# A change to a kernel

A Trainium2 kernel in Tile for eight cores. Each change is traced through the code before it is run; then its result is given, and at the end why.

## The inputs

From the reference program:

~~~python
D_MODEL = 2048
BATCH = 1
SEQ = 512
DEPTH = 1
CHUNK = 64
D_MIX = D_MODEL
SB_HEADS = 8
SB_HEAD_DIM = 128
SB_WIDTH = SB_HEADS * SB_HEAD_DIM
SB_BLOCK = 128
SG_GROUPS = 8
SG_WIDTH = D_MIX - SB_WIDTH
SG_GROUP_DIM = SG_WIDTH // SG_GROUPS
SG_BLOCK = 128
IN_WIDTH = 3 * SB_WIDTH + 2 * SG_WIDTH
PEER_HEADS = 8
PEER_N_KEYS = 128
PEER_N_EXPERTS = PEER_N_KEYS * PEER_N_KEYS
PEER_KEY_DIM = 128
PEER_TOPK = 16
PEER_TOKEN_BLOCK = 128
RMS_EPS = 1e-6
kernel_name = 'hybrid_stickbreak_gmlp_peer'
_drawn_inputs = setup_float32
def setup_float32(seed: int = 0) -> dict:
    key = jax.random.key(0)
    ks = jax.random.split(key, 16)
    f32 = jnp.float32
    nrm = lambda k, shape, scale: jax.random.normal(k, shape, f32) * scale
    gain = lambda k, shape: 1.0 + 0.02 * jax.random.normal(k, shape, f32)
    return {
        'x': jax.random.normal(ks[0], (BATCH, SEQ, D_MODEL), f32),
        'norm_mix': gain(ks[1], (DEPTH, D_MODEL)),
        'w_in': nrm(ks[2], (DEPTH, D_MODEL, IN_WIDTH), D_MODEL ** -0.5),
        'q_norm': gain(ks[3], (DEPTH, SB_HEAD_DIM)),
        'k_norm': gain(ks[4], (DEPTH, SB_HEAD_DIM)),
        'sg_norm': gain(ks[5], (DEPTH, SG_GROUPS, SG_GROUP_DIM)),
        'sg_w': nrm(ks[6], (DEPTH, SG_GROUPS, SG_BLOCK, SG_BLOCK), SG_BLOCK ** -0.5),
        'sg_b': 1.0 + 0.1 * jax.random.normal(ks[7], (DEPTH, SG_GROUPS, SG_BLOCK), f32),
        'out_norm_sb': gain(ks[8], (DEPTH, SB_WIDTH)),
        'out_norm_sg': gain(ks[9], (DEPTH, SG_WIDTH)),
        'w_out': nrm(ks[10], (DEPTH, D_MIX, D_MODEL), D_MIX ** -0.5),
        'norm_ffn': gain(ks[11], (DEPTH, D_MODEL)),
        'peer_w_query': nrm(ks[12], (DEPTH, D_MODEL, PEER_HEADS * 2 * PEER_KEY_DIM), D_MODEL ** -0.5),
        'peer_sub_keys': nrm(ks[13], (DEPTH, 2, PEER_N_KEYS, PEER_KEY_DIM), PEER_KEY_DIM ** -0.5),
        'peer_u': nrm(ks[14], (DEPTH, PEER_N_EXPERTS, D_MODEL), D_MODEL ** -0.5),
        'peer_v': nrm(ks[15], (DEPTH, PEER_N_EXPERTS, D_MODEL), PEER_HEADS ** -0.5),
    }
def setup_float32(seed=0):
    import zlib
    import numpy as np
    out = dict(_drawn_inputs(seed))
    spreads = {}
    factors = {'q_norm': 5.451,
     'k_norm': 5.368,
     'sg_norm': 4.2,
     'out_norm_sb': 3.449,
     'out_norm_sg': 3.451,
     'norm_ffn': 3.034}
    for name, (base, spread) in spreads.items():
        noise = np.random.default_rng([zlib.crc32(name.encode()), seed]).standard_normal(out[name].shape)
        drawn = base * np.exp(spread * noise) if base else spread * noise
        out[name] = __import__('jax').numpy.asarray(drawn.astype(out[name].dtype))
    for name, factor in factors.items():
        out[name] = (out[name] * factor).astype(out[name].dtype)
    return out
def setup_inputs():
    return {k: jnp.asarray(v).astype(jnp.bfloat16) for k, v in setup_float32(0).items()}
~~~

## The kernel

This version passes the check below. Parts that the changes do not touch are left out, as marked.

~~~python
from contextlib import ExitStack
import concourse.bass as bass
from concourse import mybir
from concourse.masks import make_identity
BF = mybir.dt.bfloat16
F32 = mybir.dt.float32
U32 = mybir.dt.uint32
AF = mybir.ActivationFunctionType
ALU = mybir.AluOpType
AX = mybir.AxisListType
GROUPS = [list(range(8))]
EPS = 1e-6
NEG = -3.0e38
KB = 1024
ET = mybir.EngineType
def input_shard_spec():
    s = ("core_a", "core_b", "hbm")
    return {
        "w_out": (None, None, s),
        "peer_w_query": (None, None, s),
        "peer_u": (None, s, None),
        "peer_v": (None, s, None),
        "sg_w": (None, s, None, None),
        "sg_b": (None, s, None),
        "sg_norm": (None, s, None),
        "out_norm_sb": (None, s),
        "out_norm_sg": (None, s),
        "norm_ffn": (None, s),
    }
def kernel(tc, ins, outs):
    nc = tc.nc
    out = outs[0]
    with ExitStack() as es:
        const = es.enter_context(tc.sbuf_pool(name="const", bufs=1))
        uvp = es.enter_context(tc.sbuf_pool(name="uvp", bufs=20))
        ph = es.enter_context(tc.sbuf_pool(name="ph", bufs=1))
        small = es.enter_context(tc.sbuf_pool(name="small", bufs=1))
        psb = es.enter_context(tc.psum_pool(name="psb", bufs=5))
        pst = es.enter_context(tc.psum_pool(name="pst", bufs=1))
        psu = es.enter_context(tc.psum_pool(name="psu", bufs=2))
        es.enter_context(tc.manual_schedule(engines={ET.PE, ET.DVE, ET.Activation}))
        def big(name):
            return psb.tile([128, 512], F32, name=name, tag="big")
        def tpb(name):
            return pst.tile([128, 1024], BF, name=name, tag="tp")
        def tpf(name):
            return pst.tile([128, 512], F32, name=name, tag="tp")
        def utp(name):
            return psu.tile([128, 1024], BF, name=name, tag="utp")
        def sm(shape, name, dt=F32):
            return small.tile(shape, dt, name=name, tag=name)
        pid = nc.sync.partition_id()
        xt = []
        for t in range(4):
            x_t = ph.tile([128, 2048], BF, name=f"x{t}", offset=t * 4 * KB)
            nc.sync.dma_start(out=x_t[:], in_=ins["x"][0, t * 128:(t + 1) * 128, :])
            xt.append(x_t)
        prow = const.tile([16, 128], BF, name="prow")
        prowq = const.tile([2, 128], BF, name="prowq")
        prows = const.tile([3, 128], BF, name="prows")
# ... lines 61 to 63 left out
        for c in range(4):
            w_c = ph.tile([128, 4, 640], BF, name=f"win{c}", offset=40 * KB + c * 5 * KB)
            win.append(w_c)
        def load_w(cols):
            for c in range(4):
                for s in cols:
                    src = wn[0, c * 512:(c + 1) * 512, bass.ds(pid * 128 + s * 1024, 128)]
                    nc.sync.dma_start(out=win[c][:, :, s * 128:(s + 1) * 128],
                                      in_=src.rearrange("(k p) c -> p k c", p=128))
        load_w((0,))
        nc.sync.dma_start(out=prowq[0:1, :], in_=ins["q_norm"][:, :])
        nc.sync.dma_start(out=prowq[1:2, :], in_=ins["k_norm"][:, :])
        load_w((1, 4, 3, 2))
        nc.sync.dma_start(out=prows[0:1, :], in_=ins["sg_norm"][0, :, :])
        nc.sync.dma_start(out=prows[1:2, :], in_=ins["out_norm_sb"][:, :])
        nc.sync.dma_start(out=prows[2:3, :], in_=ins["out_norm_sg"][:, :])
        nfrow = const.tile([1, 256], BF, name="nfrow")
        nc.sync.dma_start(out=nfrow[:], in_=ins["norm_ffn"][:, :])
        sgb = const.tile([1, 128], BF, name="sgb")
        nc.sync.dma_start(out=sgb[:], in_=ins["sg_b"][0, :, :])
        sgw = const.tile([128, 128], BF, name="sgw")
        nc.sync.dma_start(out=sgw[:], in_=ins["sg_w"][0, 0, :, :])
        skey = const.tile([128, 2, 128], BF, name="skey")
        nc.sync.dma_start(out=skey[:], in_=ins["peer_sub_keys"][0].rearrange("s n k -> n s k"))
        x_own = const.tile([128, 4, 256], BF, name="x_own")
        nc.sync.dma_start(out=x_own[:], in_=ins["x"][0, :, bass.ds(pid * 256, 256)].rearrange("(t p) c -> p t c", p=128))
        def load_u(g):
            us = uvp.tile([128, 2048], BF, name="us", tag="uv")
            nc.sync.dma_start(out=us[:], in_=ins["peer_u"][0, g * 128:(g + 1) * 128, :])
            return us
        zsel = const.tile([128, 15], F32, name="zsel")
        nc.vector.memset(zsel[:], 0.0)
        nc.vector.memset(zsel[:, 7:8], 1.0)
        omask = const.tile([128, 8], F32, name="omask")
        nc.sync.dma_start(out=omask[:], in_=zsel[:, bass.ds(pid, 8)])
        ident = const.tile([128, 128], BF, name="ident")
        make_identity(nc, ident[:])
        identf = const.tile([128, 128], F32, name="identf")
        make_identity(nc, identf[:])
        ones = const.tile([128, 128], BF, name="ones")
        nc.gpsimd.memset(ones[:], 1.0)
        onesf = const.tile([128, 128], F32, name="onesf")
        nc.gpsimd.memset(onesf[:], 1.0)
        negones = const.tile([128, 128], BF, name="negones")
        nc.gpsimd.memset(negones[:], -1.0)
        negtri = const.tile([128, 128], BF, name="negtri")
        nc.gpsimd.affine_select(out=negtri[:], in_=negones[:], pattern=[[-1, 128]], compare_op=ALU.is_ge,
                                fill=0.0, base=0, channel_multiplier=1)
        strict = const.tile([128, 128], F32, name="strict")
        nc.gpsimd.affine_select(out=strict[:], in_=onesf[:], pattern=[[1, 128]], compare_op=ALU.is_gt,
                                fill=0.0, base=0, channel_multiplier=-1)
        zeros = const.tile([128, 128], BF, name="zeros")
        nc.gpsimd.memset(zeros[:], 0.0)
        maskneg = const.tile([128, 128], BF, name="maskneg")
        nc.gpsimd.affine_select(out=maskneg[:], in_=zeros[:], pattern=[[1, 128]], compare_op=ALU.is_gt,
                                fill=-30000.0, base=0, channel_multiplier=-1)
        eps = const.tile([128, 1], F32, name="eps")
        nc.gpsimd.memset(eps[:], EPS)
        iota = const.tile([128, 128, 16], BF, name="iota")
        nc.gpsimd.iota(iota[:], pattern=[[1, 128], [0, 16]], base=0, channel_multiplier=0,
                       allow_small_or_imprecise_dtypes=True)
        iota16 = const.tile([128, 16, 64], BF, name="iota16")
        nc.gpsimd.iota(iota16[:], pattern=[[1, 16], [0, 64]], base=0, channel_multiplier=0,
                       allow_small_or_imprecise_dtypes=True)
        nc.scalar.preload_act_table_set("natural_log_exp_and_others")
        def rstd_act(dst, src, scale):
            nc.scalar.activation(dst, src, AF.Ln, scale=scale, bias=eps[:, 0:1])
            nc.scalar.activation(dst, dst, AF.Exp, scale=-0.5)
        def hilo(pay, src, o=512, n=4):
            nc.vector.tensor_copy(pay[:, o:o + n], src)
            nc.vector.tensor_tensor(out=pay[:, o + n:o + 2 * n], in0=src, in1=pay[:, o:o + n], op=ALU.subtract)
        def sumhilo(dst, allv, o=512, n=4):
            v = allv[:, :, o:o + 2 * n].rearrange("p r (h t) -> p t h r", h=2)
            nc.vector.tensor_reduce(out=dst, in_=v, axis=AX.XY, op=ALU.add)
        gp = tpb("gp")
        nc.tensor.transpose(gp[:, 0:16], prow[0:16, :], ident[0:16, 0:16])
        gmix = const.tile([128, 16], F32, name="gmix")
        nc.vector.tensor_copy(gmix[:], gp[:, 0:16])
        ssx = sm([128, 8], "ssx")
        rsx = sm([128, 4], "rsx")
        junk = ph.tile([128, 1024], BF, name="junk", offset=20 * KB)
        junk2 = ph.tile([128, 1024], BF, name="junk2", offset=22 * KB)
        def xsq(t):
            nc.scalar.activation(junk[:], xt[t][:, 0:1024], AF.Square, accum_out=ssx[:, t:t + 1])
            nc.vector.scalar_tensor_tensor(out=junk2[:], in0=xt[t][:, 1024:2048], scalar=1.0,
                                           in1=xt[t][:, 1024:2048], op0=ALU.mult, op1=ALU.mult,
                                           accum_out=ssx[:, 4 + t:5 + t])
        hT = ph.tile([128, 16, 512], BF, name="hT", offset=24 * KB)
        xsq(0)
        for pr in range(2):
            for k4 in range(4):
                tp = psb.tile([128, 1024], BF, name=f"xT{pr}{k4}", tag="big") if k4 % 2 else utp(f"xT{pr}{k4}")
                for h in range(2):
                    for k in range(4):
                        kt = k4 * 4 + k
                        nc.tensor.transpose(tp[:, k * 256 + h * 128:k * 256 + h * 128 + 128],
                                            xt[2 * pr + h][:, kt * 128:(kt + 1) * 128], ident[:])
                for k in range(4):
                    kt = k4 * 4 + k
                    dst = hT[:, kt, pr * 256:(pr + 1) * 256]
                    if kt % 16 in (0, 2, 4, 5, 7, 9, 11, 13, 15):
                        nc.vector.tensor_scalar(out=dst, in0=tp[:, k * 256:(k + 1) * 256],
                                                scalar1=gmix[:, kt:kt + 1], scalar2=None, op0=ALU.mult)
                    else:
                        nc.scalar.activation(dst, tp[:, k * 256:(k + 1) * 256], AF.Copy, scale=gmix[:, kt:kt + 1])
            if pr == 0:
                xsq(1)
        xsq(2)
        xsq(3)
        nc.vector.tensor_tensor(out=rsx[:], in0=ssx[:, 0:4], in1=ssx[:, 4:8], op=ALU.add)
        rstd_act(rsx[:], rsx[:], 1.0 / 2048)
        def bcast_rows(dst, col, n, pool, name):
            p = tpf(name + "P")
            for t in range(n):
                dg = pool(f"{name}dg{t}")
                nc.vector.tensor_scalar(out=dg[:], in0=identf[:], scalar1=col[:, t:t + 1], scalar2=None, op0=ALU.mult)
                nc.tensor.matmul(p[:, t * 128:(t + 1) * 128], onesf[:], dg[:], start=True, stop=True)
            nc.vector.tensor_copy(dst, p[:, 0:n * 128])
        ut = []
        ust = [load_u(g) for g in range(16)]
        fills = [0, None]
        def fill(n, act_share=(1, 3)):
            for _ in range(n):
                i = fills[0]
                if i >= 32:
                    return
                g, hf = i // 2, i % 2
                if hf == 0:
                    ut.append(uvp.tile([128, 16, 128], BF, name="ut", tag="uv"))
                tp = utp(f"ut{g}{hf}")
                for k in range(8):
                    kt = hf * 8 + k
                    nc.tensor.transpose(tp[:, k * 128:(k + 1) * 128], ust[g][:, kt * 128:(kt + 1) * 128], ident[:])
                dst = ut[g][:, hf * 8:(hf + 1) * 8, :].rearrange("p k e -> p (k e)")
                if i % 5 in act_share:
                    nc.scalar.copy(dst, tp[:])
                else:
                    nc.vector.tensor_copy(dst, tp[:])
                fills[0] += 1
        def wcol(kt, s, n=1):
            return win[kt // 4][:, kt % 4, s * 128:(s + n) * 128]
        with tc.sbuf_pool(name="att", bufs=1) as att:
            def projT(s_, name):
                p = big(name)
                for kt in range(16):
                    nc.tensor.matmul(p[:], wcol(kt, s_), hT[:, kt, :], start=kt == 0, stop=kt == 15)
                return p
            def projt(s_, name, ts=(0, 1, 2, 3), p=None):
                p = p or big(name)
                for t in ts:
                    for kt in range(16):
                        nc.tensor.matmul(p[:, t * 128:(t + 1) * 128], hT[:, kt, t * 128:(t + 1) * 128], wcol(kt, s_),
                                         start=kt == 0, stop=kt == 15)
                return p
            qP = projT(0, "qP")
            gpq = utp("gpq")
            nc.tensor.transpose(gpq[:, 0:2], prowq[0:2, :], ident[0:2, 0:2])
            gqk = const.tile([128, 2], F32, name="gqk")
            nc.vector.tensor_copy(gqk[:], gpq[:, 0:2])
            nc.vector.tensor_scalar(out=gqk[:, 0:1], in0=gqk[:, 0:1], scalar1=128.0 ** -0.5, scalar2=None, op0=ALU.mult)
            rbx = ph.tile([128, 512], F32, name="rbx", offset=17 * KB)
            bcast_rows(rbx[:], rsx, 4, lambda nm: att.tile([128, 128], F32, name=nm, tag="dgx", bufs=2), "rbx")
            kP = projT(1, "kP")
            def qk1(src, name):
                qx = ph.tile([128, 512], F32, name=name + "x", offset=12 * KB)
                nc.vector.tensor_tensor(out=qx[:], in0=src[:], in1=rbx[:], op=ALU.mult)
                sq = att.tile([128, 512], BF, name=name + "sq")
                nc.scalar.activation(sq[:], qx[:], AF.Square)
                ms = tpf(name + "ms")
                nc.tensor.matmul(ms[:], ones[:], sq[:], start=True, stop=True)
                return qx, ms
            def qk2(qx, ms, gain, name):
                rs = att.tile([128, 512], F32, name="qkrs", bufs=2)
                rstd_act(rs[:], ms[:], 1.0 / 128)
                dst = att.tile([128, 512], F32, name=name + "n")
                nc.vector.scalar_tensor_tensor(out=dst[:], in0=qx[:], scalar=gain, in1=rs[:],
                                               op0=ALU.mult, op1=ALU.mult)
                return dst
            qx, qms = qk1(qP, "q")
            kx = ph.tile([128, 512], F32, name="kx", offset=14 * KB)
            nc.vector.tensor_tensor(out=kx[:], in0=kP[:], in1=rbx[:], op=ALU.mult)
            qn = qk2(qx, qms, gqk[:, 0:1], "q")
            ksq = att.tile([128, 512], BF, name="ksq")
# ... lines 247 to 254 left out
            z2 = psu.tile([128, 512], F32, name="z2", tag="utp")
# ... lines 256 to 272 left out
            def nabs(i):
                z_, n, _ = grp[i]
                ab[i] = ph.tile([128, n], F32, name=f"ab{i}", offset=i * 2 * KB)
                nc.scalar.activation(ab[i][:], z_[:, 0:n], AF.Abs)
                nc.scalar.activation(ab[i][:], ab[i][:], AF.Exp, scale=-1.0)
                nc.scalar.activation(ab[i][:], ab[i][:], AF.Ln, bias=1.0)
            def spl_(i):
                z_, n, diag = grp[i]
                f = ph.tile([128, n], F32, name=f"sp{i}", offset=6 * KB + i * 2 * KB)
                nc.vector.scalar_tensor_tensor(out=f[:], in0=z_[:, 0:n], scalar=0.0, in1=ab[i][:],
                                               op0=ALU.max, op1=ALU.add)
                for a, b in diag:
                    nc.vector.tensor_tensor(out=f[:, a:b], in0=f[:, a:b], in1=strict[:], op=ALU.mult)
                sph[i] = att.tile([128, n], BF, name=f"sph{i}")
                spl[i] = att.tile([128, n], BF, name=f"spl{i}")
                nc.vector.tensor_copy(sph[i][:], f[:])
                nc.vector.tensor_tensor(out=spl[i][:], in0=f[:], in1=sph[i][:], op=ALU.subtract)
            nabs(0)
            nabs(1)
            spl_(0)
            nabs(2)
            spl_(1)
            spl_(2)
            hv = [[sph[1][:, 0:512], spl[1][:, 0:512]], [sph[0][:, 0:384], spl[0][:, 0:384]],
                  [sph[2][:, 0:256], spl[2][:, 0:256]], [sph[0][:, 384:512], spl[0][:, 384:512]]]
            gains = const.tile([128, 3], F32, name="gains")
            nc.vector.tensor_copy(gains[:], gp2[:, 0:3])
            sgwT = const.tile([128, 128], BF, name="sgwT")
            nc.vector.tensor_copy(sgwT[:], gp2[:, 128:256])
            nc.vector.memset(sgwT[64:128, 0:64], 0.0)
            skT = const.tile([128, 2, 128], F32, name="skT")
# ... lines 304 to 306 left out
            nc.tensor.matmul(bBp[:, 128:384], ones[0:1, :], nfrow[0:1, :], start=True, stop=True)
            bB = const.tile([128, 384], F32, name="bB")
            nc.vector.tensor_copy(bB[:], bBp[:, 0:384])
            us_ = ph.tile([128, 512], F32, name="us_", offset=20 * KB)
            nc.vector.tensor_tensor(out=us_[:], in0=uP[:], in1=rbx[:], op=ALU.mult)
            vg = att.tile([128, 512], F32, name="vg")
            for t in range(4):
                nc.scalar.activation(vg[:, t * 128:(t + 1) * 128], gP[:, t * 128:(t + 1) * 128], AF.Gelu,
                                     scale=rsx[:, t:t + 1])
            uT = att.tile([128, 512], BF, name="uT")
            nc.scalar.activation(uT[:], us_[:], AF.Gelu)
            ssv = sm([128, 4], "ssv")
            vsq = ph.tile([128, 512], F32, name="vsq", offset=22 * KB)
            nc.vector.tensor_tensor(out=vsq[:], in0=vg[:], in1=vg[:], op=ALU.mult)
            nc.vector.tensor_reduce(out=ssv[:], in_=vsq[:].rearrange("p (t c) -> p t c", t=4), axis=AX.X, op=ALU.add)
            rsv = sm([128, 4], "rsv")
            rstd_act(rsv[:], ssv[:], 1.0 / 128)
            wj = [None] * 4
            for j in (3, 2, 1, 0):
                n = 512 - 128 * j
# ... lines 327 to 334 left out
                wj[j] = att.tile([128, n], BF, name=f"w{j}")
                nc.scalar.activation(wj[j][:], z_[:, 0:n], AF.Exp)
            vb = att.tile([128, 4, 128], BF, name="vb")
            nc.vector.tensor_tensor(out=vb[:], in0=vg[:].rearrange("p (t c) -> p t c", t=4),
                                    in1=rsv[:].unsqueeze(2).to_broadcast([128, 4, 128]), op=ALU.mult)
            mP = big("mP")
            for t in range(4):
                nc.tensor.matmul(mP[:, t * 128:(t + 1) * 128], vb[:, t, :], sgwT[:], start=True, stop=True)
            vv = att.tile([128, 512], BF, name="vv")
# ... lines 344 to 349 left out
            ysg = att.tile([128, 512], F32, name="ysg")
            nc.vector.scalar_tensor_tensor(out=ysg[:].rearrange("p (t c) -> p t c", t=4),
                                           in0=mP[:].rearrange("p (t c) -> p t c", t=4), scalar=gains[:, 0:1],
                                           in1=bB[:, 0:128].unsqueeze(1).to_broadcast([128, 4, 128]),
                                           op0=ALU.mult, op1=ALU.add)
            nc.vector.tensor_tensor(out=ysg[:], in0=ysg[:], in1=uT[:], op=ALU.mult)
            def send_y(src, gain, name):
                pay = att.tile([128, 520], BF, name=name + "pay")
                sq = att.tile([128, 512], BF, name=name + "ysq")
                nc.scalar.activation(sq[:], src, AF.Square)
                nc.vector.tensor_scalar(out=pay[:, 0:512], in0=src, scalar1=gain, scalar2=None, op0=ALU.mult)
                sp = tpf(name + "ss")
                for t in range(4):
                    nc.tensor.matmul(sp[:, t:t + 1], sq[:, t * 128:(t + 1) * 128], ones[:, 0:1], start=True, stop=True)
                hilo(pay, sp[:, 0:4])
                return pay
            pay_sg = send_y(ysg[:], gains[:, 2:3], "sg")
            pay_sb = send_y(yP[:], gains[:, 1:2], "sb")
            ysg_all = ph.tile([128, 8, 520], BF, name="sgall", offset=60 * KB)
            ysb_all = ph.tile([128, 8, 520], BF, name="sball", offset=69 * KB)
            with tc.collective(replica_groups=GROUPS, shared_outs=[ysg_all[:], ysb_all[:]], sems=2) as cc:
                i0 = cc.remote_dma_broadcast_einops(ysg_all[:], pay_sg[:], remote_sem=cc.sems[0], repeat="R p f -> S p R f")
                i1 = cc.remote_dma_broadcast_einops(ysb_all[:], pay_sb[:], remote_sem=cc.sems[1], repeat="R p f -> S p R f")
                cc.wait_inc(cc.sems[0], i0, acquire=[ysg_all[:]])
                cc.wait_inc(cc.sems[1], i1, acquire=[ysb_all[:]])
            fill(8)
            wo = ph.tile([128, 16, 256], BF, name="wo", offset=40 * KB)
            nc.sync.dma_start(out=wo[:], in_=ins["w_out"][0].rearrange("(k p) c -> p k c", p=128))
            wq = ph.tile([128, 16, 256], BF, name="wq", offset=48 * KB)
            nc.sync.dma_start(out=wq[:], in_=ins["peer_w_query"][0].rearrange("(k p) c -> p k c", p=128))
            def ystat(allv, name):
                rs = sm([128, 4], name)
                sumhilo(rs[:], allv)
                rstd_act(rs[:], rs[:], 1.0 / 1024)
                return rs
            rs_sg = ystat(ysg_all, "rssg")
            xP = []
            x1t = ph.tile([128, 4, 256], F32, name="x1t", offset=24 * KB)
            for t in range(4):
                p = big(f"xP{t}")
                xP.append(p)
                for r in range(8):
                    nc.tensor.matmul(p[:, 0:256], ysg_all[:, r, t * 128:(t + 1) * 128], wo[:, 8 + r, :],
                                     start=r == 0, stop=r == 7)
                nc.vector.scalar_tensor_tensor(out=x1t[:, t, :], in0=p[:, 0:256], scalar=rs_sg[:, t:t + 1],
                                               in1=x_own[:, t, :], op0=ALU.mult, op1=ALU.add)
            fill(3)
            rs_sb = ystat(ysb_all, "rssb")
            x1 = const.tile([128, 4, 256], BF, name="x1")
            ss2 = sm([128, 4], "ss2")
            xgs = [None] * 4
            def x1_mm(t):
                p = xP[t]
                for r in range(8):
                    nc.tensor.matmul(p[:, 256:512], ysb_all[:, r, t * 128:(t + 1) * 128], wo[:, r, :],
                                     start=r == 0, stop=r == 7)
            def x1_el(t):
                x1f = ph.tile([128, 256], F32, name=f"x1f{t}", offset=28 * KB + t * KB)
                nc.vector.scalar_tensor_tensor(out=x1f[:], in0=xP[t][:, 256:512], scalar=rs_sb[:, t:t + 1],
                                               in1=x1t[:, t, :], op0=ALU.mult, op1=ALU.add)
                xg = ph.tile([128, 256], BF, name=f"xg{t}", offset=32 * KB + t * 512)
                nc.vector.tensor_tensor(out=xg[:], in0=x1f[:], in1=bB[:, 128:384], op=ALU.mult)
                xgs[t] = xg
                jk = ph.tile([128, 256], BF, name=f"jk{t}", offset=34 * KB + t * 512)
                nc.scalar.activation(jk[:], x1f[:], AF.Square, accum_out=ss2[:, t:t + 1])
                nc.scalar.copy(x1[:, t, :], x1f[:])
            h2p = [tpb("h2p0"), utp("h2p1")]
            h2pay = []
            def x1_tr(t):
                hf, i = t // 2, t % 2
                for j in range(2):
                    nc.tensor.transpose(h2p[hf][:, j * 256 + i * 128:j * 256 + (i + 1) * 128],
                                        xgs[t][:, j * 128:(j + 1) * 128], ident[:])
            def x1_pay(hf):
                pay = ph.tile([128, 516], BF, name=f"h2pay{hf}", offset=36 * KB + hf * 2 * KB)
                hilo(pay, ss2[:, 2 * hf:2 * hf + 2], 512, 2)
                nc.vector.tensor_copy(pay[:, 0:512], h2p[hf][:, 0:512])
                h2pay.append(pay)
            x1_mm(0)
            x1_el(0)
# ... lines 430 to 441 left out
            h2 = [ph.tile([128, 8, 516], BF, name=f"h2{hf}", offset=hf * 8256) for hf in range(2)]
            with tc.collective(replica_groups=GROUPS, shared_outs=[h[:] for h in h2], sems=2) as cc:
                inc = [cc.remote_dma_broadcast_einops(h2[hf][:], h2pay[hf][:], remote_sem=cc.sems[hf],
                                                      repeat="R p f -> S p R f") for hf in range(2)]
                for hf in range(2):
                    cc.wait_inc(cc.sems[hf], inc[hf], acquire=[h2[hf][:]])
            fill(7)
        kts = [(r, j) for r in range(8) for j in range(2)]
        h2s = ph.tile([128, 16, 512], BF, name="h2s", offset=60 * KB)
        with tc.sbuf_pool(name="gb", bufs=1) as gb:
            qa = [big("qa0"), big("qa1")]
            rs2 = sm([128, 4], "rs2")
            def h2stat(hf):
                hs = slice(2 * hf, 2 * hf + 2)
                sumhilo(rs2[:, hs], h2[hf], 512, 2)
                rstd_act(rs2[:, hs], rs2[:, hs], 1.0 / 2048)
                rb = gb.tile([128, 256], BF, name=f"rb{hf}")
                return hs, rb
            def qmm(hf, m):
                for i, (r, j) in enumerate(kts):
                    nc.tensor.matmul(qa[m][:, hf * 256:(hf + 1) * 256], wq[:, 2 * r + j, m * 128:(m + 1) * 128],
                                     h2[hf][:, r, j * 256:(j + 1) * 256], start=i == 0, stop=i == 15)
            def h2scale(hf, rb):
                for r in range(8):
                    nc.vector.tensor_tensor(out=h2s[:, 2 * r:2 * r + 2, hf * 256:(hf + 1) * 256],
                                            in0=h2[hf][:, r, 0:512].rearrange("p (j t) -> p j t", j=2),
                                            in1=rb[:].unsqueeze(1).to_broadcast([128, 2, 256]), op=ALU.mult)
            rbs = []
            for hf in range(2):
                qmm(hf, 0)
                hs, rb = h2stat(hf)
                bcast_rows(rb[:], rs2[:, hs], 2,
                           lambda nm: gb.tile([128, 128], F32, name=nm, tag="dg2", bufs=2), f"rb{hf}")
                qmm(hf, 1)
                h2scale(hf, rb)
            qs = [None, None]
            qsq = [None, None]
            for m in range(2):
                qs[m] = ph.tile([128, 512], F32, name=f"qs{m}", offset=56 * KB + m * 2 * KB)
                qsq[m] = ph.tile([128, 512], BF, name=f"qsq{m}", offset=21 * KB + m * KB)
                nc.scalar.copy(qs[m][:], qa[m][:])
            for m in range(2):
                nc.scalar.activation(qsq[m][:], qa[m][:], AF.Square)
            fill(2, ())
            act = ph.tile([128, 16, 512], BF, name="act", offset=24 * KB)
            AC = (0, 1, 2, 3, 4)
            def ustage(g):
                ap_ = big(f"a{g}")
                for i in range(16):
                    nc.tensor.matmul(ap_[:], ut[g][:, i, :], h2s[:, i, :], start=i == 0, stop=i == 15)
                nc.scalar.activation(act[:, g, :], ap_[:], AF.Gelu)
            sP = [big("s1P"), big("s2P")]
            for m in range(2):
                for t in range(4):
                    nc.tensor.matmul(sP[m][:, t * 128:(t + 1) * 128], qs[m][:, t * 128:(t + 1) * 128], skT[:, m, :],
                                     start=True, stop=True)
            ssqP = tpf("ssqP")
            for t in range(4):
                for m in range(2):
                    nc.tensor.matmul(ssqP[:, t:t + 1], qsq[m][:, t * 128:(t + 1) * 128], ones[:, 0:1],
                                     start=m == 0, stop=m == 1)
            ssq = sm([128, 4], "ssq")
            nc.scalar.copy(ssq[:], ssqP[:, 0:4])
            sc = sm([128, 4], "sc")
            nc.vector.tensor_tensor(out=sc[:], in0=rs2[:], in1=rs2[:], op=ALU.mult)
            nc.vector.tensor_tensor(out=sc[:], in0=sc[:], in1=ssq[:, 0:4], op=ALU.mult)
            rstd_act(sc[:], sc[:], 1.0 / 256)
            for g in range(5):
                ustage(g)
                fill(4, AC)
            tv = gb.tile([128, 2, 4, 16], F32, name="tv")
            ti = gb.tile([128, 2, 4, 16], U32, name="ti")
            for m in range(2):
                for t in range(4):
                    s_in = sP[m][:, t * 128:(t + 1) * 128]
                    wk = gb.tile([128, 128], F32, name="wk", bufs=2)
# ... lines 518 to 522 left out
            tib = gb.tile([128, 2, 64], BF, name="tib")
            nc.vector.tensor_copy(tib[:], ti[:].rearrange("p m t k -> p m (t k)"))
            cand = ph.tile([128, 4, 16, 16], F32, name="cand", offset=16896)
            nc.vector.tensor_tensor(out=cand[:], in0=tv[:, 0, :, :].unsqueeze(3).to_broadcast([128, 4, 16, 16]),
                                    in1=tv[:, 1, :, :].unsqueeze(2).to_broadcast([128, 4, 16, 16]), op=ALU.add)
            cv = gb.tile([128, 4, 16], F32, name="cv")
            ci = gb.tile([128, 4, 16], U32, name="ci")
            for t in range(4):
                c_in = cand[:, t, :, :].rearrange("p a b -> p (a b)")
                wk2 = gb.tile([128, 256], F32, name="wk2", bufs=2)
# ... lines 533 to 537 left out
            trip = gb.tile([128, 3, 64], BF, name="trip")
            gd = gb.tile([128, 4, 16], F32, name="gd")
# ... lines 540 to 546 left out
            nc.vector.tensor_tensor(out=trip[:, 2, :].rearrange("p (t k) -> p t k", t=4), in0=gd[:],
                                    in1=gz[:].unsqueeze(2).to_broadcast([128, 4, 16]), op=ALU.mult)
            ab2 = gb.tile([128, 2, 64], U32, name="ab2")
            civ = ci[:].rearrange("p t k -> p (t k)")
            nc.vector.tensor_scalar(out=ab2[:, 0, :], in0=civ, scalar1=4, scalar2=None, op0=ALU.logical_shift_right)
            nc.vector.tensor_scalar(out=ab2[:, 1, :], in0=civ, scalar1=15, scalar2=None, op0=ALU.bitwise_and)
            abb = gb.tile([128, 2, 64], BF, name="abb")
            nc.vector.tensor_copy(abb[:], ab2[:])
            for m in range(2):
                eq = gb.tile([128, 16, 64], BF, name="eq")
# ... lines 557 to 559 left out
                pr_ = ph.tile([128, 4, 16, 16], BF, name=f"pr{m}", offset=56 * KB + m * 2 * KB)
                nc.vector.tensor_tensor(out=pr_[:], in0=eqv,
                                        in1=tib[:, m, :].rearrange("p (t a) -> p t a", t=4).unsqueeze(2).to_broadcast([128, 4, 16, 16]),
                                        op=ALU.mult)
                with nc.allow_low_precision("integers below 128 are exact in bf16"):
                    nc.vector.tensor_reduce(out=trip[:, m, :].rearrange("p (t k) -> p t k", t=4), in_=pr_[:],
                                            axis=AX.X, op=ALU.add)
            ustage(5)
            ustage(6)
            src = gb.tile([16, 8, 3, 64], BF, name="src")
            for q0, qn_ in ((0, 2), (2, 1)):
# ... lines 571 to 575 left out
                for q in range(q0, q0 + qn_):
                    nc.vector.tensor_copy(src[:, :, q, :],
                                          tr[0:16, (q - q0) * 512:(q - q0 + 1) * 512].rearrange("p (s t) -> p s t", s=8))
            ustage(7)
            ustage(8)
            rec = gb.tile([128, 3, 64], BF, name="rec")
            with tc.collective(replica_groups=GROUPS, shared_outs=[rec[:]], sems=1) as cc:
# ... lines 583 to 586 left out
            gs = ph.tile([128, 128, 64], BF, name="gs", offset=40 * KB)
            for c in range(4):
                oh2 = gb.tile([128, 128, 16], BF, name="oh2", bufs=2)
                oh1 = gb.tile([128, 128, 16], BF, name="oh1", bufs=2)
                tsl = slice(c * 16, (c + 1) * 16)
                nc.vector.tensor_tensor(out=oh2[:], in0=iota[:],
                                        in1=rec[:, 1, tsl].unsqueeze(1).to_broadcast([128, 128, 16]), op=ALU.is_equal)
                nc.vector.tensor_tensor(out=oh1[:], in0=iota[:],
                                        in1=rec[:, 0, tsl].unsqueeze(1).to_broadcast([128, 128, 16]), op=ALU.is_equal)
                nc.vector.tensor_tensor(out=oh1[:], in0=oh1[:],
                                        in1=rec[:, 2, tsl].unsqueeze(1).to_broadcast([128, 128, 16]), op=ALU.mult)
                ustage(9 + c)
                for b in range(4):
                    gp4 = psu.tile([128, 512], F32, name=f"gp{c}{b}", tag="utp")
                    for i in range(4):
                        t = b * 4 + i
                        nc.tensor.matmul(gp4[:, i * 128:(i + 1) * 128], oh2[:, :, t], oh1[:, :, t], start=True, stop=True)
                    t0 = c * 16 + b * 4
                    dst = gs[:, :, t0:t0 + 4].rearrange("p i t -> p t i")
                    srcv = gp4[:].rearrange("p (t i) -> p t i", t=4)
                    nc.scalar.copy(dst, srcv)
            grec = ph.tile([128, 8, 16, 64], BF, name="grec", offset=0)
            with tc.collective(replica_groups=GROUPS, shared_outs=[grec[:]], sems=1) as cc:
                inc = cc.remote_dma_broadcast_einops(
                    grec[:].rearrange("p r g t -> p r (g t)"),
# ... lines 612 to 614 left out
            for g in range(13, 16):
                ustage(g)
            vt = []
            for g in range(16):
                v_g = uvp.tile([128, 2048], BF, name="vt", tag="uv")
                nc.sync.dma_start(out=v_g[:], in_=ins["peer_v"][0, g * 128:(g + 1) * 128, :])
                vt.append(v_g)
            for g in range(16):
                nc.vector.tensor_tensor(out=act[:, g, :].rearrange("p (r t) -> p r t", r=8),
                                        in0=act[:, g, :].rearrange("p (r t) -> p r t", r=8),
                                        in1=grec[:, :, g, :], op=ALU.mult)
            pend = []
            def finish_piece():
                t, pi, d0, d1, base, rcv = pend.pop(0)
                nd = d1 - d0
                oc = ph.tile([128, nd * 64], BF, name=f"oc{t}{pi}", offset=56 * KB + t * 512 + d0 * 128)
                with nc.allow_low_precision("summed in fp32, rounded once"):
                    nc.vector.tensor_reduce(out=oc[:], in_=rcv[:].rearrange("p r f -> p f r"), axis=AX.X, op=ALU.add)
                orow = ph.tile([128, 8, nd, 64], BF, name=f"orow{t}{pi}", offset=40 * KB + base)
# ... lines 634 to 641 left out
            for t in range(4):
                pieces = ((0, 4),) if t < 3 else ((0, 3), (3, 4))
                for pi, (d0, d1) in enumerate(pieces):
                    nd = d1 - d0
                    base = (t % 2) * 4 * KB + pi * 3 * KB
                    part = ph.tile([128, 8, nd, 64], BF, name=f"part{t}{pi}", offset=base)
# ... lines 648 to 661 left out
                    rcv = ph.tile([128, 8, nd * 64], BF, name=f"rcv{t}{pi}", offset=8 * KB + base)
# ... lines 663 to 670 left out
~~~

## The check

Each version is built for the chip and then run in the instruction-level simulator with its race detector on. The run must end, and the outputs must be finite and agree with the reference within bounds. A version can fail by a data race, a semaphore race, a deadlock, NaN or inf, wrong values, a read of memory that it has not written, or a refusal by the build. The simulator fills memory that was never written with NaN and refuses most reads of bytes that still belong to an earlier tile. Tile gives a tile its slot at its first write; tiles of one tag take their slots in the order in which the code first writes them, while other ready work may be reordered; a deadlock over slots is found when the kernel is built.

## Change 1, to the kernel above

~~~diff
--- before.py
+++ after.py
@@ -32,7 +32,7 @@
     out = outs[0]
     with ExitStack() as es:
         const = es.enter_context(tc.sbuf_pool(name="const", bufs=1))
-        uvp = es.enter_context(tc.sbuf_pool(name="uvp", bufs=20))
+        uvp = es.enter_context(tc.sbuf_pool(name="uvp", bufs=17))
         ph = es.enter_context(tc.sbuf_pool(name="ph", bufs=1))
         small = es.enter_context(tc.sbuf_pool(name="small", bufs=1))
         psb = es.enter_context(tc.psum_pool(name="psb", bufs=5))
@@ -161,7 +161,7 @@
                 for k in range(4):
                     kt = k4 * 4 + k
                     dst = hT[:, kt, pr * 256:(pr + 1) * 256]
-                    if kt % 16 in (0, 2, 4, 5, 7, 9, 11, 13, 15):
+                    if k4 in ((0, 2), (0, 2, 3))[pr]:
                         nc.vector.tensor_scalar(out=dst, in0=tp[:, k * 256:(k + 1) * 256],
                                                 scalar1=gmix[:, kt:kt + 1], scalar2=None, op0=ALU.mult)
                     else:
@@ -180,7 +180,18 @@
                 nc.tensor.matmul(p[:, t * 128:(t + 1) * 128], onesf[:], dg[:], start=True, stop=True)
             nc.vector.tensor_copy(dst, p[:, 0:n * 128])
         ut = []
-        ust = [load_u(g) for g in range(16)]
+        wo = []
+        wq = []
+        for h in (1, 0):
+            w = uvp.tile([128, 8, 256], BF, name="wo", tag="uv")
+            nc.sync.dma_start(out=w[:], in_=ins["w_out"][0, h * 1024:(h + 1) * 1024, :].rearrange("(k p) c -> p k c", p=128))
+            wo.insert(0, w)
+        for h in range(2):
+            w = uvp.tile([128, 8, 256], BF, name="wq", tag="uv")
+            nc.sync.dma_start(out=w[:], in_=ins["peer_w_query"][0, h * 1024:(h + 1) * 1024, :].rearrange("(k p) c -> p k c", p=128))
+            wq.append(w)
+        NRAW = 9
+        ust = [load_u(g) for g in range(NRAW)]
         fills = [0, None]
         def fill(n, act_share=(1, 3)):
             for _ in range(n):
@@ -200,6 +211,8 @@
                 else:
                     nc.vector.tensor_copy(dst, tp[:])
                 fills[0] += 1
+                if hf == 1 and len(ust) < 16:
+                    ust.append(load_u(len(ust)))
         def wcol(kt, s, n=1):
             return win[kt // 4][:, kt % 4, s * 128:(s + n) * 128]
         with tc.sbuf_pool(name="att", bufs=1) as att:
@@ -222,7 +235,7 @@
             nc.vector.tensor_copy(gqk[:], gpq[:, 0:2])
             nc.vector.tensor_scalar(out=gqk[:, 0:1], in0=gqk[:, 0:1], scalar1=128.0 ** -0.5, scalar2=None, op0=ALU.mult)
             rbx = ph.tile([128, 512], F32, name="rbx", offset=17 * KB)
-            bcast_rows(rbx[:], rsx, 4, lambda nm: att.tile([128, 128], F32, name=nm, tag="dgx", bufs=2), "rbx")
+            bcast_rows(rbx[:], rsx, 4, lambda nm: att.tile([128, 128], F32, name=nm, tag="dgx", bufs=4), "rbx")
             kP = projT(1, "kP")
             def qk1(src, name):
                 qx = ph.tile([128, 512], F32, name=name + "x", offset=12 * KB)
@@ -292,6 +305,21 @@
             spl_(0)
             nabs(2)
             spl_(1)
+            us_ = ph.tile([128, 512], F32, name="us_", offset=20 * KB)
+            nc.vector.tensor_tensor(out=us_[:], in0=uP[:], in1=rbx[:], op=ALU.mult)
+            vg = att.tile([128, 512], F32, name="vg")
+            for t in range(4):
+                nc.scalar.activation(vg[:, t * 128:(t + 1) * 128], gP[:, t * 128:(t + 1) * 128], AF.Gelu,
+                                     scale=rsx[:, t:t + 1])
+            uT = att.tile([128, 512], BF, name="uT")
+            nc.scalar.activation(uT[:], us_[:], AF.Gelu)
+            ssv = sm([128, 4], "ssv")
+            vsq = ph.tile([128, 512], F32, name="vsq", offset=22 * KB)
+            nc.vector.tensor_tensor(out=vsq[:], in0=vg[:], in1=vg[:], op=ALU.mult)
+            nc.vector.tensor_reduce(out=ssv[:], in_=vsq[:].rearrange("p (t c) -> p t c", t=4), axis=AX.X, op=ALU.add)
+            nc.scalar.preload_act_table_set("natural_log_exp_and_others")
+            rsv = sm([128, 4], "rsv")
+            rstd_act(rsv[:], ssv[:], 1.0 / 128)
             spl_(2)
             hv = [[sph[1][:, 0:512], spl[1][:, 0:512]], [sph[0][:, 0:384], spl[0][:, 0:384]],
                   [sph[2][:, 0:256], spl[2][:, 0:256]], [sph[0][:, 384:512], spl[0][:, 384:512]]]
@@ -307,20 +335,6 @@
             nc.tensor.matmul(bBp[:, 128:384], ones[0:1, :], nfrow[0:1, :], start=True, stop=True)
             bB = const.tile([128, 384], F32, name="bB")
             nc.vector.tensor_copy(bB[:], bBp[:, 0:384])
-            us_ = ph.tile([128, 512], F32, name="us_", offset=20 * KB)
-            nc.vector.tensor_tensor(out=us_[:], in0=uP[:], in1=rbx[:], op=ALU.mult)
-            vg = att.tile([128, 512], F32, name="vg")
-            for t in range(4):
-                nc.scalar.activation(vg[:, t * 128:(t + 1) * 128], gP[:, t * 128:(t + 1) * 128], AF.Gelu,
-                                     scale=rsx[:, t:t + 1])
-            uT = att.tile([128, 512], BF, name="uT")
-            nc.scalar.activation(uT[:], us_[:], AF.Gelu)
-            ssv = sm([128, 4], "ssv")
-            vsq = ph.tile([128, 512], F32, name="vsq", offset=22 * KB)
-            nc.vector.tensor_tensor(out=vsq[:], in0=vg[:], in1=vg[:], op=ALU.mult)
-            nc.vector.tensor_reduce(out=ssv[:], in_=vsq[:].rearrange("p (t c) -> p t c", t=4), axis=AX.X, op=ALU.add)
-            rsv = sm([128, 4], "rsv")
-            rstd_act(rsv[:], ssv[:], 1.0 / 128)
             wj = [None] * 4
             for j in (3, 2, 1, 0):
                 n = 512 - 128 * j
@@ -373,10 +387,6 @@
                 cc.wait_inc(cc.sems[0], i0, acquire=[ysg_all[:]])
                 cc.wait_inc(cc.sems[1], i1, acquire=[ysb_all[:]])
             fill(8)
-            wo = ph.tile([128, 16, 256], BF, name="wo", offset=40 * KB)
-            nc.sync.dma_start(out=wo[:], in_=ins["w_out"][0].rearrange("(k p) c -> p k c", p=128))
-            wq = ph.tile([128, 16, 256], BF, name="wq", offset=48 * KB)
-            nc.sync.dma_start(out=wq[:], in_=ins["peer_w_query"][0].rearrange("(k p) c -> p k c", p=128))
             def ystat(allv, name):
                 rs = sm([128, 4], name)
                 sumhilo(rs[:], allv)
@@ -389,11 +399,10 @@
                 p = big(f"xP{t}")
                 xP.append(p)
                 for r in range(8):
-                    nc.tensor.matmul(p[:, 0:256], ysg_all[:, r, t * 128:(t + 1) * 128], wo[:, 8 + r, :],
+                    nc.tensor.matmul(p[:, 0:256], ysg_all[:, r, t * 128:(t + 1) * 128], wo[1][:, r, :],
                                      start=r == 0, stop=r == 7)
                 nc.vector.scalar_tensor_tensor(out=x1t[:, t, :], in0=p[:, 0:256], scalar=rs_sg[:, t:t + 1],
                                                in1=x_own[:, t, :], op0=ALU.mult, op1=ALU.add)
-            fill(3)
             rs_sb = ystat(ysb_all, "rssb")
             x1 = const.tile([128, 4, 256], BF, name="x1")
             ss2 = sm([128, 4], "ss2")
@@ -401,7 +410,7 @@
             def x1_mm(t):
                 p = xP[t]
                 for r in range(8):
-                    nc.tensor.matmul(p[:, 256:512], ysb_all[:, r, t * 128:(t + 1) * 128], wo[:, r, :],
+                    nc.tensor.matmul(p[:, 256:512], ysb_all[:, r, t * 128:(t + 1) * 128], wo[0][:, r, :],
                                      start=r == 0, stop=r == 7)
             def x1_el(t):
                 x1f = ph.tile([128, 256], F32, name=f"x1f{t}", offset=28 * KB + t * KB)
@@ -445,7 +454,7 @@
                                                       repeat="R p f -> S p R f") for hf in range(2)]
                 for hf in range(2):
                     cc.wait_inc(cc.sems[hf], inc[hf], acquire=[h2[hf][:]])
-            fill(7)
+            fill(5)
         kts = [(r, j) for r in range(8) for j in range(2)]
         h2s = ph.tile([128, 16, 512], BF, name="h2s", offset=60 * KB)
         with tc.sbuf_pool(name="gb", bufs=1) as gb:
@@ -459,7 +468,7 @@
                 return hs, rb
             def qmm(hf, m):
                 for i, (r, j) in enumerate(kts):
-                    nc.tensor.matmul(qa[m][:, hf * 256:(hf + 1) * 256], wq[:, 2 * r + j, m * 128:(m + 1) * 128],
+                    nc.tensor.matmul(qa[m][:, hf * 256:(hf + 1) * 256], wq[(2 * r + j) // 8][:, (2 * r + j) % 8, m * 128:(m + 1) * 128],
                                      h2[hf][:, r, j * 256:(j + 1) * 256], start=i == 0, stop=i == 15)
             def h2scale(hf, rb):
                 for r in range(8):
@@ -485,11 +494,16 @@
             fill(2, ())
             act = ph.tile([128, 16, 512], BF, name="act", offset=24 * KB)
             AC = (0, 1, 2, 3, 4)
-            def ustage(g):
+            def ustage(g, hooks=()):
                 ap_ = big(f"a{g}")
                 for i in range(16):
+                    for at, fn in hooks:
+                        if at == i:
+                            fn()
                     nc.tensor.matmul(ap_[:], ut[g][:, i, :], h2s[:, i, :], start=i == 0, stop=i == 15)
                 nc.scalar.activation(act[:, g, :], ap_[:], AF.Gelu)
+            def fa():
+                fill(1, AC)
             sP = [big("s1P"), big("s2P")]
             for m in range(2):
                 for t in range(4):
@@ -507,8 +521,7 @@
             nc.vector.tensor_tensor(out=sc[:], in0=sc[:], in1=ssq[:, 0:4], op=ALU.mult)
             rstd_act(sc[:], sc[:], 1.0 / 256)
             for g in range(5):
-                ustage(g)
-                fill(4, AC)
+                ustage(g, ((0, fa), (5, fa), (10, fa)))
             tv = gb.tile([128, 2, 4, 16], F32, name="tv")
             ti = gb.tile([128, 2, 4, 16], U32, name="ti")
             for m in range(2):
@@ -564,7 +577,7 @@
                 with nc.allow_low_precision("integers below 128 are exact in bf16"):
                     nc.vector.tensor_reduce(out=trip[:, m, :].rearrange("p (t k) -> p t k", t=4), in_=pr_[:],
                                             axis=AX.X, op=ALU.add)
-            ustage(5)
+            ustage(5, ((0, fa), (5, fa), (10, fa)))
             ustage(6)
             src = gb.tile([16, 8, 3, 64], BF, name="src")
             for q0, qn_ in ((0, 2), (2, 1)):
@@ -595,8 +608,7 @@
                                         in1=rec[:, 0, tsl].unsqueeze(1).to_broadcast([128, 128, 16]), op=ALU.is_equal)
                 nc.vector.tensor_tensor(out=oh1[:], in0=oh1[:],
                                         in1=rec[:, 2, tsl].unsqueeze(1).to_broadcast([128, 128, 16]), op=ALU.mult)
-                ustage(9 + c)
-                for b in range(4):
+                def gchunk(b, c=c, oh1=oh1, oh2=oh2):
                     gp4 = psu.tile([128, 512], F32, name=f"gp{c}{b}", tag="utp")
                     for i in range(4):
                         t = b * 4 + i
@@ -605,6 +617,7 @@
                     dst = gs[:, :, t0:t0 + 4].rearrange("p i t -> p t i")
                     srcv = gp4[:].rearrange("p (t i) -> p t i", t=4)
                     nc.scalar.copy(dst, srcv)
+                ustage(9 + c, [(4 * b, lambda b=b: gchunk(b)) for b in range(4)])
             grec = ph.tile([128, 8, 16, 64], BF, name="grec", offset=0)
             with tc.collective(replica_groups=GROUPS, shared_outs=[grec[:]], sems=1) as cc:
                 inc = cc.remote_dma_broadcast_einops(
~~~

### Trace

1. The diff, hunk by hunk.
   - `uvp` goes from `bufs=20` to 17 (tag "uv", 4 KiB a slot).
   - The `hT` evacuation split is chosen by `k4` and `pr` instead of `kt`.
   - `wo` and `wq` become two `[128, 8, 256]` tiles each on tag "uv", loaded early. Raw `us` preloads drop from 16 to `NRAW = 9`.
   - `fill` loads one more `us` after each second half.
   - `dgx` goes from 2 to 4 buffers (512 bytes each).
   - The `us_`/`vg`/`uT`/`ssv`/`vsq`/`rsv` block moves before `spl_(2)`, with an activation table preload.
   - The old `wo`/`wq` at ph 40 KB and 48 KB go, and their readers are re-indexed.
   - `fill(3)` goes, and `fill(7)` becomes `fill(5)`.
   - `ustage` takes hooks, and fills and gp4 chunks run inside its matmul loop.

2. Evacuation split. For `pr=0`, k4 0 and 2 go to Vector and 1 and 3 to Scalar. For `pr=1`, 0, 2 and 3 go to Vector. Every kt is still written once, with `gmix[:, kt:kt+1]`. Both engines may read PSUM and write SBUF, and one bank now has one reading engine. Closed.

3. New weight indices. `wo.insert(0, w)` with h = 1 then 0 leaves `wo[0]` holding rows 0..1023 and `wo[1]` rows 1024..2047. Old `wo[:, 8 + r, :]` is row 1024 + 128r, so `wo[1][:, r, :]` matches; `wo[0][:, r, :]` matches rows 128r. For `wq`, index 2r+j = 0 gives [0][0], 7 gives [0][7], 8 gives [1][0], and 15 gives [1][7]. All match. The bytes are 8·256·2 = 4096, which is one slot.

4. Moved block. `us_` sits at 20..22 KB and `vsq` at 22..24 KB. `ab0..2` use 0..6 KB, `sp0..2` 6..12 KB, and `rbx` 17..19 KB, so none overlap. `junk` and `junk2`, the earlier owners of those ranges, were last used by `xsq`. `rsx` and `rbx` are written earlier. The writers of `uP` and `gP` fall in left-out lines, so the exact place cannot be checked. The added preload names the set needed by the Ln/Exp that follow. No fault shows.

5. Tag "uv", first writes up to the end of `fill(8)`. Do 17 slots hold? Firsts in code order are wo 2, wq 2, us0..8 = 13. Then ut0 (14), us9 (15), ut1 (16), us10 (17).
   - ut2 is the 18th. us0 and us1 have been fully transposed by i=3, so two are free: live 16.
   - us11 is the 19th with us0..us2 released: live 16.
   - ut3 is the 20th, 3 released: live 17.
   - us12 is the 21st. It follows i=7, so us3 is released too: live 17.
   The pool is exactly full but nothing waits on later work, provided slots are taken from whichever are free.

6. Between `fill(8)` and `fill(5)`. `wo[1]` is last read in the xP loop and `wo[0]` in `x1_mm`. Part of the x1 sequence is left out (430 to 441); at best both `wo` tiles are released there. Live is then 15: wq 2, us4..12 = 9, ut0..3 = 4.

7. `fill(5)` by hand, if the left-out lines contain no fill: i = 8..12.
   - i=8: g=4, hf=0, first write of ut4. Live 16.
   - i=9: us4 released, us13 loaded. Live 16.
   - i=10: ut5. Live 17.
   - i=11: us5 released, `len(ust)` is 14, so us14 is loaded. Live 17: wq 2, us6..14 = 9, ut0..5 = 6.
   - i=12: g=6, hf=0, `ut.append(uvp.tile(...))`, and its copy is the first write of ut6. That would be the 18th live tile.

8. Can any of the 17 be released before that copy?
   - us6's second half is i=13, which belongs to `fill(2, ())`, after the query stage. us7..us14 are read later still.
   - ut0..ut5 are read by `ustage(0)` onward.
   - `wq[0]` and `wq[1]` are both read by every `qmm(hf, m)`, so their last reader is `qmm(1, 1)`.
   The slot for ut6 can therefore come only from `wq`, after `qmm(1, 1)`.

9. Can `qmm(1, 1)` run while the copy waits? For i=12, `i % 5` is 2, not in `(1, 3)`, so the copy is `nc.vector.tensor_copy(dst, tp[:])`. `manual_schedule` names PE, DVE and Activation, so their code order stands; the Trainium skill's PSUM page also gives VectorE as a strict FIFO. After this copy on Vector come `sumhilo` of `h2stat(0)` and the `dg` products of `bcast_rows`. On PE the order is `qmm(0, 0)`, then `matmul(p[...], onesf[:], dg[:])`, then `qmm(0, 1)`, and later `qmm(1, 1)`. The broadcast matmul needs `dg` from Vector. Vector waits for a slot that `qmm(1, 1)` must release; PE cannot reach `qmm(1, 1)` without Vector. That is a cycle.

10. Could another order break it? us14 is first written before ut6 in code order, so ut6 cannot take its slot instead. If the left-out lines hold fills, more `ut` tiles would be asked for before `qmm`, each pair adding one net live tile, so the shortage comes earlier. In the old code `wq` lay in `ph`, and of 20 slots each new `ut` beyond the fourth could take a spent `us` slot; no such dependence existed.

11. Later places, briefly. Once `wq` was free there would be room: us 9 + ut 7 = 16, and us15 is the last load. The fills total 8+5+2+15+3 = 33, so all 32 would be reached and `return` covers the extra. `gchunk` binds c, oh1 and oh2 by default arguments, and its hook binds b. The gp4 matmuls interleave with an open accumulation into `ap_`, but "big" and "utp" are separate tiles in separate banks, so the has_written clearing of one bank does not reach the other.

12. Weighing: indices, operands and the moved block hold as far as printed. The slot shortage at ut6 does not depend on timing: 17 tiles are live, and the only releasable ones wait behind the waiting copy. The forecast is that the build finds a slot deadlock.

Verdict before the run: it deadlocks (chance of passing: 6 in 100).

### Result

The version deadlocked.

~~~text
concourse.bass_interp.DeadlockException: Deadlock detected!
Tile ut_1014 (needed by I-1024, InstTensorCopy from kernel.py::212) is waiting for a slot of tag 'uv' of pool 'uvp' (bufs=17); all of that tag's slots are held by us_1012, us_352, us_354, us_356, us_760, us_783, us_806, us_829, us_989, ut_739, ut_762, ut_785, ut_808, ut_968, ut_991, wq_336, wq_338.
If the tiles on a line above must be live at the same time, raise bufs= for their tag or give some of them another tag.
Core 0, ins I-1049, InstTensorReduce from kernel.py::137 deadlocked waiting for instruction I-1024, InstTensorCopy from kernel.py::212 to start in instruction I-1049
Core 0, ins I-1050, InstActivation from kernel.py::130 deadlocked waiting for instruction I-1049, InstTensorReduce from kernel.py::137 to complete in instruction I-1050
Core 0, ins I-1051, InstActivation from kernel.py::131 deadlocked waiting for instruction I-1050, InstActivation from kernel.py::130 to complete in instruction I-1051
Core 0, ins I-1055, InstTensorScalarPtr from kernel.py::179 deadlocked waiting for instruction I-1051, InstActivation from kernel.py::131 to complete in instruction I-1055
Core 0, ins I-1055, InstTensorScalarPtr from kernel.py::179 deadlocked waiting for instruction I-1049, InstTensorReduce from kernel.py::137 to start in instruction I-1055
Core 0, ins I-1056, InstMatmult from kernel.py::180 deadlocked waiting for instruction I-1055, InstTensorScalarPtr from kernel.py::179 to complete in instruction I-1056
Core 0, ins I-1058, InstTensorScalarPtr from kernel.py::179 deadlocked waiting for instruction I-1051, InstActivation from kernel.py::131 to complete in instruction I-1058
Core 0, ins I-1058, InstTensorScalarPtr from kernel.py::179 deadlocked waiting for instruction I-1055, InstTensorScalarPtr from kernel.py::179 to start in instruction I-1058
[cut]
~~~

## Trying a fix

Steps 7 to 9 found this fault. `ut_1014` is ut6, needed by copy I-1024; the listed holders are nine `us`, six `ut`, `wq_336` and `wq_338`. `bufs=17` leaves ut6 waiting behind `qmm(1, 1)`. The repair here supplies the eighteenth slot.

~~~diff
--- before.py
+++ after.py
@@ -33,5 +33,5 @@
     with ExitStack() as es:
         const = es.enter_context(tc.sbuf_pool(name="const", bufs=1))
-        uvp = es.enter_context(tc.sbuf_pool(name="uvp", bufs=17))
+        uvp = es.enter_context(tc.sbuf_pool(name="uvp", bufs=18))
         ph = es.enter_context(tc.sbuf_pool(name="ph", bufs=1))
         small = es.enter_context(tc.sbuf_pool(name="small", bufs=1))
~~~

With 18 slots ut6 starts, and `qmm(1, 1)` later frees both `wq`. Then us15 brings 16 live tiles and ut7 brings 17; each later `ut` fits because raw tiles and finished `ut` tiles leave. The pool grows from 68 to 72 KiB, below the old 80, against 1 KiB more for `dgx`. The risk is a hidden fault in the moved block or the hooks, whose printed order shows no cycle. Chance of passing: 87 in 100.

The patched version passed the check.

The run confirms that one more slot ends the deadlock and that the check finds no second fault behind it; the patched version was not run on a chip. The patch cures the fault and adds no order. It gives up 4 KiB a partition, one of the three slots saved by the change. By recount `NRAW = 8` would also fit ut6 into 17 slots; that was not run. The moved block and the hooks were not tested alone.

## Why change 1 failed

The rule is that a tile takes its slot at its first write, so a tag needs as many slots as tiles are live there, unless a release can come without the waiting writer or anything ordered behind it. Here the only release would come from `wq`, whose last reader stands on PE, in the fixed code order, behind broadcast matmuls that need `dg` products, and those stand behind the waiting copy on Vector. Before the change `wq` lay in `ph`, off this tag, and each `ut` after the fourth could take a spent `us` slot of 20.

On a chip. The build stops while the instructions are being ordered, so no program exists and nothing reaches a chip.

The trace in hindsight. Steps 7 to 9 decided it, and they hold. Step 10's aside, that fills in the left-out lines would bring the shortage earlier, does not hold in general: one more fill would put i=13 before `qmm`, and its transposes on PE, which need only the other "utp" slot, would release us6 for ut6. Steps 6 and 7 rested on left-out lines, stated as "if the left-out lines contain no fill", and the holder list bears that out. Step 4 left the writers of `uP` and `gP` open; the patched version passed with the moved block in place. Step 11's counts also recount.

To carry over. When a change moves long-lived weights onto a rotating tag and cuts its `bufs`, count the live tiles at each first write up to the weights' last reader. Where the count exceeds `bufs`, check whether the waiting writer's engine must first feed that reader or work ordered ahead of it on its engine.
